# A change to a kernel

A Trainium2 kernel in raw Bass. Each change is traced through the code before it is run; then its result is given, and at the end why.

## The inputs

From the reference program:

~~~python
D_MODEL = 1024
BATCH = 1
SEQ = 512
DEPTH = 2
MLA_HEADS = 4
MLA_Q_LORA = 256
MLA_KV_LORA = 128
MLA_D_NOPE = 128
MLA_D_ROPE = 64
MLA_D_V = 128
ROPE_THETA = 10000.0
DIFF_HEADS = 4
DIFF_D_QK = 64
DIFF_D_V = 2 * DIFF_D_QK
SSD_HEADS = 16
SSD_HEAD_DIM = 64
SSD_D_INNER = SSD_HEADS * SSD_HEAD_DIM
SSD_GROUPS = 4
SSD_STATE = 128
SSD_CONV = 4
SSD_CHUNK = 128
SSD_CONV_DIM = SSD_D_INNER + 2 * SSD_GROUPS * SSD_STATE
D_MIX = MLA_HEADS * MLA_D_V + DIFF_HEADS * DIFF_D_V + SSD_D_INNER
IN_SIZES = (MLA_Q_LORA, MLA_KV_LORA, MLA_D_ROPE,
            DIFF_HEADS * 2 * DIFF_D_QK, DIFF_HEADS * 2 * DIFF_D_QK, DIFF_HEADS * DIFF_D_V,
            SSD_D_INNER, SSD_CONV_DIM, SSD_HEADS)
N_IN = sum(IN_SIZES)
MOE_GROUPS = 4
MOE_EXPERTS_PER_GROUP = 8
N_EXPERTS = MOE_GROUPS * MOE_EXPERTS_PER_GROUP
MOE_TOP_K = 2
D_EXPERT = 512
MOE_BLOCK = 128
Q_BLOCK = 128
NORM_EPS = 1e-6
SUBLN_EPS = 1e-5
kernel_name = 'hybrid_mla_diff_ssd_hmoe'
~~~

The reference program's inputs, by name, type and shape:

~~~text
x: float32 [1, 512, 1024]
c: float32 [1, 1024]
positions: int32 [1, 512]
w_ada: float32 [2, 1024, 6144]
b_ada: float32 [2, 6144]
norm1_w: float32 [2, 1024]
w_in: float32 [2, 1024, 5072]
mla_q_norm_w: float32 [2, 256]
mla_w_uq: float32 [2, 256, 768]
mla_kv_norm_w: float32 [2, 128]
mla_w_ukv: float32 [2, 128, 1024]
diff_lambda: float32 [2, 4, 64]
diff_subln_w: float32 [2, 128]
ssd_conv_w: float32 [2, 4, 2048]
ssd_conv_b: float32 [2, 2048]
ssd_dt_bias: float32 [2, 16]
ssd_a_log: float32 [2, 16]
ssd_d: float32 [2, 16]
ssd_norm_w: float32 [2, 1024]
w_out: float32 [2, 2048, 1024]
norm2_w: float32 [2, 1024]
router_w_group: float32 [2, 1024, 4]
router_b_group: float32 [2, 4]
router_w_expert: float32 [2, 1024, 32]
router_b_expert: float32 [2, 32]
exp_w_gate: float32 [2, 32, 1024, 512]
exp_w_up: float32 [2, 32, 1024, 512]
exp_w_down: float32 [2, 32, 512, 1024]
final_norm_w: float32 [1024]
~~~

## The kernel

This version passes the check below. Parts that the changes do not touch are left out, as marked.

~~~python
import math
from contextlib import ExitStack
import numpy as np
import concourse.bass as bass
from concourse import mybir
F32 = mybir.dt.float32
F32R = mybir.dt.float32r
BF16 = mybir.dt.bfloat16
I32 = mybir.dt.int32
U32 = mybir.dt.uint32
ALU = mybir.AluOpType
ACT = mybir.ActivationFunctionType
AX = mybir.AxisListType.X
P = 128
T, D, L = 512, 1024, 2
TT, KT = T // P, D // P
# ... lines 17 to 19 left out
SH, SP_, SG, SN_, SC = 16, 64, 4, 128, 4
DI = SH * SP_
# ... lines 22 to 33 left out
LANES_A, CAP_A, CAP_B, N_A = 128, 128, 32, 9
OUT_OF_RANGE = 1 << 14
NEXT_LAYER = 44
CH = 512
CHE = KT * CH
# ... lines 39 to 45 stand in the diff
R_LANES, R_CYC, R_SETS, R_THR, R_FORCE, R_KROW, R_KCOL, R_EROW, R_ECOL, R_HALF = 0, 320, 364, 460, 508, 511, 543, 544, 545, 546
R_ALL = 547
def routing_constants():
    i = np.arange(P)
    r = np.zeros((P, R_ALL), np.float32)
    r[:, 0:LANES_A] = i
    r[:, LANES_A:LANES_A + 64] = LANES_A + np.arange(64)
    r[:, LANES_A + 64:R_CYC] = LANES_A + 32 * (i // 64) + i % 32
    r[:, R_CYC:R_CYC + V_MAX] = np.arange(V_MAX)
# ... lines 55 to 58 left out
    limits[:, 0, :] = np.where(np.arange(16) < T // CAP_A, CAP_A * np.arange(16), 2 * T)
    limits[:, 1:3, :] = CAP_B * np.arange(16)
    first = -np.arange(NE, dtype=np.float32)
# ... lines 62 to 66 left out
    r[0:NE, R_EROW] = P * np.arange(NE) + 1
    r[0:NE, R_ECOL] = np.arange(NE)
    r[:, R_HALF] = (i // 32) % 2 - 2
    return r
def shape_constants():
    c = np.zeros((P, C_N), np.float32)
    i = np.arange(P)
    c[:, C_ID:C_ID + P] = np.eye(P)
# ... lines 75 to 77 left out
    c[:, C_CM + 384:C_CM + 512] = np.where(i[:, None] >= i[None, :], 0.0, NEG)
    c[:, C_D4:C_D4 + 4] = 4.0 - np.arange(4)
    c[:, C_D32:C_D32 + 32] = 32.0 - np.arange(32)
    c[:, C_E32:C_E32 + 32] = np.arange(32)
    c[:, C_K8:C_K8 + 8] = np.arange(8)
    inv = (1.0 / (np.float32(10000.0) ** (np.arange(0, DR, 2, dtype=np.float32) / np.float32(DR)))).astype(np.float32)
    c[:, C_INV] = np.tile(inv, 4)
    c[0:64, C_PH], c[64:96, C_PH], c[96:128, C_PH] = 0.25, 0.5, 0.0
# ... lines 86 to 91 stand in the diff
        pay[:, :, s, 0] = tok + 1
        pay[:, :, s, 1] = 2 * tok + s + 1
    lam = np.array([[0.8 - 0.6 * math.exp(-0.3 * l), 1.0 - (0.8 - 0.6 * math.exp(-0.3 * l)), l * NE * P] for l in range(L)], np.float32)
    eids = np.zeros((1, 48), np.int32)
    eids[0, NEXT_LAYER:NEXT_LAYER + L] = [min(l + 1, L - 1) for l in range(L)]
# ... lines 97 to 119 left out
TRN = numbered([("H", t, q) for t in range(TT) for q in range(2)] + ["P"] + [("T", m) for m in range(12)] + ["AT"])
X_UNITS = 8
CHUNKS = [("A", j) for j in range(4)] + [("I", j) for j in range(10)] + ["U"] + [("A", j) for j in range(4, 12)] \
    + [("O", j) for j in range(4)]
CHN = numbered(CHUNKS)
NCH = len(CHUNKS)
CHUNK_DMAS = {("I", 9): 3, "U": 7}
# ... lines 127 to 129 left out
def slot_count(n):
    return sum(16 * CHUNK_DMAS.get(CHUNKS[m], 1) for m in range(2, n + 1) if chunk_slot(m) == chunk_slot(n))
UNITS = 6
U_GATE, U_UP, U_SMALL, U_DOWN0, U_DOWN1, U_SMALL_DOWN = 1, 2, 3, 4, 5, 6
def hybrid_kernel(nc, x, c, positions, w_ada, b_ada, norm1_w, w_in, mla_q_norm_w, mla_w_uq, mla_kv_norm_w, mla_w_ukv,
                  diff_lambda, diff_subln_w, ssd_conv_w, ssd_conv_b, ssd_dt_bias, ssd_a_log, ssd_d, ssd_norm_w,
                  w_out, norm2_w, router_w_group, router_b_group, router_w_expert, router_b_expert,
                  exp_w_gate, exp_w_up, exp_w_down, final_norm_w,
                  k_const, k_pay, k_route, k_lam, k_eid, out, h2_rows, expert_rows, slot_table):
    with ExitStack() as ctx:
        at = {}
        def sb(name, shape, dt=F32):
            at[name] = (nc.sbuf_base + 31) // 32 * 32
            return ctx.enter_context(nc.sbuf_tensor(name, shape, dt))
        def sem(name):
            s = ctx.enter_context(nc.semaphore(name))
            layer_sems.append(s)
            return s
# ... lines 148 to 150 left out
        RING = sb("ring", [P, 2, CHE])
        OV = sb("ov", [P, 4 * CHE])
        X = sb("x_sb", [P, TT, D])
        HT = sb("ht", [P, KT, T])
        MOD = sb("mod", [P, 6, D])
        YA = sb("ya", [P, 2, NH, T])
        F = sb("f_area", [P, 6144])
        TRIG = sb("trig", [P, T])
# ... lines 159 to 164 stand in the diff
        COND = sb("cond", [P, KT])
        SM = sb("small", [P, 832])
        WDT = sb("w_dt", [P, KT, SH])
        WR = sb("w_router", [P, KT, NG + NE])
        PAY = sb("pay", [P, TT, 2, 3])
        TBI = sb("tables", [P, 5, V_MAX], I32)
        EBC = sb("small_experts", [1, 2, V_MAX], I32)
        EID = sb("eid", [1, 48], I32)
        GIDX = [sb(f"gidx{s}", [P, 1], U32) for s in range(2)]
        SIDX = sb("sidx", [P, 2], U32)
        WIDX = [sb(f"widx{k}", [P, 1], U32) for k in range(2)]
        WROW0 = sb("first_rows", [P, 1], U32)
        SLOT = [RING[:, 0, :], RING[:, 1, :]] + [OV[:, j * CHE:(j + 1) * CHE] for j in range(4)]
        def ov(at, *shape):
            n = int(np.prod(shape))
            v = OV[:, at:at + n]
            return v if len(shape) == 1 else v.rearrange("p (a b) -> p a b", a=shape[0])
        def fa(at, *shape):
            n = int(np.prod(shape))
            v = F[:, at:at + n]
            return v if len(shape) == 1 else v.rearrange("p (a b) -> p a b", a=shape[0])
        XS, Z, BTOK, BT, CT = ov(0, TT, DI), ov(4096, TT, DI), ov(8192, TT, T), ov(10240, SG, T), ov(12288, SG, T)
# ... lines 187 to 209 left out
        NW2, SNW = MOD[:, 0], MOD[:, 1]
        def rounded(name, region, first, *shape):
            return nc.alloc_sbuf_tensor_at(name, [P, *shape], F32R, offset=at[region] + 4 * first)
        def at_slot(j):
            return ("ring", j * CHE) if j < 2 else ("ov", (j - 2) * CHE)
        W_L = [rounded(f"w_low{j}", *at_slot(j), CHE) for j in range(6)]
        W_H = [rounded(f"w_high{k}", "f_area", 2048 * k, 2048) for k in range(2)]
        yaf = YA[:, :, :, :].rearrange("p a h t -> p (a h t)")
        htf = HT[:, :, :].rearrange("p k t -> p (k t)")
        HN_H, HN_L = rounded("hn_high", "ya", 0, KT, T), rounded("hn_low", "mod", 2 * D, KT, T)
        IN_H = [rounded(f"in_high{k}", "ov", 4096 + 2048 * k, 2048) for k in range(2)] + W_H[0:2]
        OUT_H = [rounded(f"out_high{k}", "ov", a, 4, CH) for k, a in enumerate((14336, 12288))]
        Y = [HT[:, 0:4], HT[:, 4:8], YA[:, 1], YA[:, 0]]
        Y_H = [rounded(f"y_high{k}", "f_area", 2048 * k, 4, T) for k in range(2)]
        Y_L = [rounded(f"y_low{k}", a, b, 4, T) for k, (a, b) in enumerate((("ht", 0), ("ht", 2048), ("ya", 2048), ("ya", 0)))]
# ... lines 225 to 227 left out
        XGB, YBB, HB = F[0:64, 4096:5120], fa(5632, 512), MOD[0:64, 0, 0:512]
# ... lines 229 to 235 left out
        SEL = CON[:, C_SEL:C_SEL + 1]
        ID, UU, SU, ONE = (CON[:, a:a + P] for a in (C_ID, C_U, C_SU, C_ONE))
        def sm(at, *shape):
            n = int(np.prod(shape))
# ... lines 240 to 242 left out
            return v
        SS, MS, RS = sm(0, TT), sm(4, TT), sm(8, TT)
        DTT, ADT, ACS, NACS, EACS, DEND, ETOT, STMP = (sm(16 + 64 * k, TT, SH) for k in range(8))
        ANEG = sm(528, SH)
        MX, NB_, SE, RR = sm(544, 4), sm(548, 4), sm(552, 4), sm(556, 4)
# ... lines 248 to 255 stand in the diff
        GL, GE, PEN = sm(608, TT, NG), sm(624, TT, NG), sm(640, TT, NG)
        LANE, CYC = sm(656, 2 * TT), sm(664, 2 * TT)
        CNT, KCOL, RANK, BSEL, LMX = (SM[0:NE, 672 + k:673 + k] for k in range(5))
        SETS, KK, NV, BS, FIRST, SBS = (SM[0:NE, 680 + 4 * k:683 + 4 * k] for k in range(6))
        PROW = sm(704, 1)
# ... lines 261 to 281 left out
        s_late = sem("s_late")
        s_route = sem("s_route")
        s_first = sem("s_first")
        s_acc = sem("s_acc")
        s_accf = [sem("s_accf0"), sem("s_accf1")]
        s_tr = sem("s_tr")
# ... lines 288 to 293 left out
        s_hr = sem("s_hr")
        s_conv = sem("s_conv")
        s_sx = sem("s_sx")
        s_dt1 = sem("s_dt1")
        s_dt2 = sem("s_dt2")
# ... lines 299 to 304 stand in the diff
        s_mx = sem("s_mx")
        s_mt = sem("s_mt")
        s_yd = sem("s_yd")
        s_st = sem("s_st")
        s_ydf = sem("s_ydf")
# ... lines 310 to 410 left out
        def tr_bank(name):
            n = TRN[name]
            return PS[2 + n % 2], s_trf[n % 2], n // 2 + 1
        def evacuated(eng, name):
            _, free, k = acc_bank(name)
            eng.wait_ge(free, k)
        def turned_out(eng, name):
            _, free, k = tr_bank(name)
            eng.wait_ge(free, k)
        def flat(v):
            return v.rearrange("p a b -> p (a b)")
# ... lines 422 to 455 left out
        def _(sp):
            sp.dma_start(CON[:, :], k_const).then_inc(s_con, 16)
# ... lines 458 to 460 left out
            sp.dma_start(SM[:, 304:816].bitcast(I32), positions.partition_broadcast(P)).then_inc(s_con, 16)
# ... lines 462 to 468 left out
            with sp.Fori(0, L) as l:
                def rows(w, o, n):
                    return w[bass.ds(l, 1), :, o:o + n].rearrange("a (k p) n -> p (a k) n", p=P)
                def load_chunk(n):
# ... lines 473 to 483 left out
                    elif name == "U":
                        uq = dst[:, 0:2048].rearrange("p (k h n) -> p k h n", k=2, h=NH)
                        for k in range(2):
                            src = mla_w_uq[bass.ds(l, 1), k * P:(k + 1) * P, :].rearrange("a p (h n) -> (a p) h n", h=NH)
                            for a, b, o in ((0, 192, 0), (192, 224, 160), (224, 256, 128)):
                                sp.dma_start(uq[:, k, :, a:b], src[:, :, o:o + b - a]).then_inc(landed, 16)
                        sp.dma_start(dst[:, 2048:3072],
                                     mla_w_ukv[bass.ds(l, 1)].rearrange("a p n -> (a p) n")).then_inc(landed, 16)
                    else:
                        j = name[1]
                        sp.dma_start(dst.rearrange("p (f n) -> p f n", f=4),
                                     w_out[bass.ds(l, 1), OUT_ROWS[j] * 512:(OUT_ROWS[j] + 1) * 512, :]
                                     .rearrange("a (f p) n -> p (a f) n", p=P)).then_inc(landed, 16)
                small = [(ROWS[R_NW1:R_NW1 + 8, :], norm1_w[bass.ds(l, 1)].rearrange("a (m p) -> (a m) p", p=P)),
                         (ROWS[R_BADA:R_BADA + 16, :], b_ada[bass.ds(l, 1), 0:2 * D].rearrange("a (m p) -> (a m) p", p=P)),
                         (ROWS[R_CW:R_CW + 64, :], ssd_conv_w[bass.ds(l, 1)].rearrange("a k (m p) -> (a k m) p", p=P)),
                         (ROWS[R_CB:R_CB + 16, :], ssd_conv_b[bass.ds(l, 1)].rearrange("a (m p) -> (a m) p", p=P)),
                         (ROWS[R_QN:R_QN + 2, :], mla_q_norm_w[bass.ds(l, 1)].rearrange("a (m p) -> (a m) p", p=P)),
                         (ROWS[R_KN:R_KN + 1, :], mla_kv_norm_w[bass.ds(l, 1)]),
                         (ROWS[R_SUB:R_SUB + 1, :], diff_subln_w[bass.ds(l, 1)]),
                         (BC[:, B_LAM:B_LAM + 256], diff_lambda[bass.ds(l, 1)].rearrange("a k d -> a (k d)").partition_broadcast(P)),
                         (WDT[:, :, :], rows(w_in, O_DT, SH)),
                         (WR[:, :, 0:NG], rows(router_w_group, 0, NG)),
                         (WR[:, :, NG:], rows(router_w_expert, 0, NE))]
                for at, n, w in ((B_DTB, SH, ssd_dt_bias), (B_ALOG, SH, ssd_a_log), (B_D, SH, ssd_d),
                                 (B_RB, NG, router_b_group), (B_RB + NG, NE, router_b_expert), (B_LI, 3, k_lam)):
                    small.append((BC[:, at:at + n], w[bass.ds(l, 1)].partition_broadcast(P)))
# ... lines 511 to 516 left out
                        load_chunk(5)
                    sp.dma_start(dst, src).then_inc(s_par if 16 * k < N_PAR else s_par2, 16)
                def load_bias(a, b):
                    sp.dma_start(MOD[:, a:b, :].rearrange("p a n -> p (a n)"),
                                 b_ada[bass.ds(l, 1), a * D:b * D].partition_broadcast(P)).then_inc(s_bada, 16)
                sp.dma_start(POSR.bitcast(I32), positions.partition_broadcast(P)).then_inc(s_pos, 16)
# ... lines 523 to 534 stand in the diff
                                 w.rearrange("a b (p k) n -> p (a b k) n", p=P)).then_inc(s_small[m], 16)
                sp.wait_ge(s_o, TT)
                sp.dma_start(routing(0, R_ALL), k_route).then_inc(s_route, 16)
                for t in range(TT):
                    sp.wait_ge(s_h2, t + 1)
                    sp.dma_start(h2_rows[t * P:(t + 1) * P, :], H2R[t % 3]).then_inc(s_h2st, 16)
# ... lines 541 to 547 left out
                with sp.Fori(0, more) as i:
                    e = [sp.value_load(EBC[0:1, s, bass.ds(i + 1, 1)], min_val=0, max_val=NE - 1) for s in range(2)]
# ... lines 550 to 558 left out
                following = sp.value_load(EID[0:1, bass.ds(l + NEXT_LAYER, 1)], min_val=0, max_val=L - 1)
                for j in range(2):
                    load_ada(bass.ds(following, 1), j)
# ... lines 562 to 567 left out
            sp.dma_start(MOD[:, 0], final_norm_w.rearrange("(a d) -> a d", a=1).partition_broadcast(P)).then_inc(s_fw, 16)
# ... lines 569 to 575 left out
        def _(pool):
            pool.wait_ge(s_con, 80)
            half = CON[:, C_HALF:C_HALF + 1]
            matrix_rows = [w.rearrange("l e (p k) n -> (l e p) (k n)", p=P) for w in (exp_w_gate, exp_w_up, exp_w_down)]
            half_rows = expert_rows.rearrange("t (h n) -> (t h) n", h=2)
            def rstd(dst, src, n, done):
                pool.tensor_tensor(dst, src, half.broadcast_to([P, n]), ALU.pow).then_inc(done, 1)
            pool.wait_ge(s_msx, 1)
            rstd(RS, MS, TT, s_rsx)
            with pool.Fori(0, L) as l:
# ... lines 586 to 616 left out
                def next_column(dst, c, i, k):
                    n = dst.shape[0]
                    pool.tensor_copy(dst, TBI[0:n, c, bass.ds(i + 1, 1)].bitcast(U32)).then_inc(s_pch, 1)
                    after(s_pch, i * 4 + (2 + k))
                def cycle(i, ahead):
# ... lines 622 to 644 left out
                    if ahead:
                        pool.tensor_copy(SIDX[:, :], TBI[:, 2:4, bass.ds(i + 1, 1)].rearrange("p a b -> p (a b)").bitcast(U32)).then_inc(s_slot, 1)
# ... lines 647 to 660 left out
        def _(act):
# ... lines 662 to 670 left out
            with act.Fori(0, L) as l:
                chain = [0]
                def link(ins):
                    chain[0] += 1
                    ins.then_inc(s_ach, 1)
                    act.wait_ge(s_ach, chain[0])
                def acc_ready(name):
                    act.wait_ge(s_acc, ACC[name] + 1)
                    return acc_bank(name)
                def tr_ready(name):
                    act.wait_ge(s_tr, TRN[name] + 1)
                    return tr_bank(name)
                for t in range(TT):
                    for q in range(2):
                        bank, free, _ = tr_ready(("H", t, q))
                        act.activation(HT[:, 4 * q:4 * q + 4, t * P:(t + 1) * P], tiles4(bank), ACT.Copy).then_inc(free, 1)
                def quarters(j):
                    bank, free, k = acc_ready(("A", j))
                    if j >= 6:
                        act.wait_ge(s_acc, ACC[("B", j - 2)] + 1)
                    elif j in (2, 3):
                        act.wait_ge(s_mcol, j - 1)
                    act.activation((ADS if j < 4 else APS)[j % 2], bank[:, :], ACT.Copy).then_inc(free, 1)
# ... lines 694 to 697 left out
                bank, free, _ = tr_ready("P")
                act.activation(COLS[:, :], bank[:, 0:R_N], ACT.Copy).then_inc(free, 1)
                quarters(3)
                def in_high(u):
# ... lines 702 to 704 left out
                    if 2 <= u < X_UNITS:
                        act.wait_ge(s_acc, ACC[("X", 2 * u - 3)] + 1)
# ... lines 707 to 710 left out
                    act.activation(in_place(u), in_half(SLOT[in_slot(u)], u), ACT.Copy).then_inc(s_inh, 1)
                act.wait_ge(s_mcol, 4)
                in_high(0)
                for k in range(KT):
                    act.wait_ge(s_hm, k + 1)
                    act.activation(HN_H[:, k, :], HT[:, k, :], ACT.Copy).then_inc(s_hnh, 1)
                in_high(1)
                for m in range(16):
                    if 1 <= m <= 12:
                        bank, free, _ = tr_ready(("T", m - 1))
                        dst = XS[:, :, (m - 1) * P:m * P] if m <= 8 else BTOK[:, :, (m - 9) * P:(m - 8) * P]
                        act.activation(dst, bank[:, :].rearrange("p (t n) -> p t n", t=TT), ACT.Copy).then_inc(free, 1)
# ... lines 723 to 735 left out
                act.activation(ANEG, BC[:, B_ALOG:B_ALOG + SH], ACT.Exp)
                link(act.activation(flat(ACS), flat(DTT), ACT.Abs))
                link(act.activation(flat(NACS), flat(ACS), ACT.Exp, scale=-1.0))
                act.activation(flat(EACS), flat(NACS), ACT.Ln, bias=1.0).then_inc(s_dt2, 1)
                act.wait_ge(s_lam, 1)
                act.activation(LT, LT, ACT.Exp).then_inc(s_dt2, 1)
                act.wait_ge(s_acs, 1)
# ... lines 743 to 750 stand in the diff
                        g = 2 * hf + q
                        link(act.activation(JSS, Z[:, cc, 256 * g:256 * g + 256], ACT.Square, accum_out=SSG[:, cc, g:g + 1]))
                    act.sem_inc(s_ssg, 1)
                def fill_out(k):
                    name, m = SSD_FILL[k]
                    bank, free, _ = acc_ready((name, m))
                    act.activation({"DQ": DQT, "DK": DKT, "DV": DVT}[name][:, m, :], bank[:, :], ACT.Copy,
                                   scale=DIFF_SCALE if name == "DQ" else 1.0).then_inc(free, 1)
                for cc in range(TT):
                    for g in range(SG):
# ... lines 761 to 790 left out
                def turned(k):
# ... lines 792 to 795 left out
                    act.activation(PT[:, 0:i + 1, i * P:(i + 1) * P],
                                   PS[6][:, 0:(i + 1) * P].rearrange("p (j q) -> p j q", j=i + 1), ACT.Copy).then_inc(s_pt, 1)
# ... lines 798 to 802 left out
                def filled(name):
# ... lines 804 to 812 left out
                    elif kind == "C" and m < 3:
                        bank, free, _ = acc_ready(name)
                        act.activation(CS[m], bank[:, :], ACT.Square).then_inc(s_csq, 1)
                        act.activation(CQT[:, m, :] if m < 2 else CKVT, bank[:, :], ACT.Copy).then_inc(free, 1)
                    elif kind == "Y":
                        bank, free, _ = acc_ready(name)
                        act.activation(HT[:, 4 * (m % 2):4 * (m % 2) + 4, m // 2 * P:(m // 2 + 1) * P], tiles4(bank), ACT.Copy).then_inc(free, 1)
                    elif kind in ("QN", "KN", "V"):
                        bank, free, _ = acc_ready(name)
                        dst = {"QN": QN, "KN": KN, "V": VT}[kind]
                        act.activation(dst[:, m, :], bank[:, :], ACT.Copy, scale=MLA_SCALE if kind == "QN" else 1.0).then_inc(free, 1)
                def inputs_high(j):
# ... lines 825 to 827 left out
                    act.activation(Y_H[j % 2][:, :, :], Y[j], ACT.Copy).then_inc(s_yh, 1)
                def out_high(v):
# ... lines 830 to 834 left out
                    act.activation(OUT_H[v % 2][:, :, :], out_half(SLOT[n % 2], v), ACT.Copy).then_inc(s_wh, 1)
# ... lines 836 to 864 left out
                def feature_major2(t):
                    act.wait_ge(s_nt, t + 1)
                    for q in range(2):
                        ins = act.activation(H2T[:, 4 * q:4 * q + 4, t * P:(t + 1) * P],
                                             PS[2 * t + q][:, :].rearrange("p (k t) -> p k t", k=4), ACT.Copy)
# ... lines 870 to 878 left out
                act.activation(flat(GE), flat(GE), ACT.Exp).then_inc(s_gf, 1)
                act.wait_ge(s_ge, 2)
                act.activation(RW, RW, ACT.Exp).then_inc(s_gf, 1)
                def rows_large(count):
                    act.wait_ge(s_xt, count)
                    act.activation(XTA[:, 0:4, :], tiles4(PS[0]), ACT.Copy)
                    act.activation(XTA[:, 4:8, :], tiles4(PS[1]), ACT.Copy).then_inc(s_xta, 1)
                def cycle(i, ahead):
# ... lines 887 to 889 left out
                    act.activation(XTB[:, :, :], PS[4][:, :].rearrange("p (k t) -> p k t", k=KT), ACT.Copy).then_inc(s_xtb, 1)
                    act.wait_ge(s_hta, i + 1)
                    act.activation(HTA[:, :, :], tiles4(PS[0]), ACT.Copy).then_inc(s_htae, 1)
# ... lines 893 to 895 left out
                    act.activation(HTB[:, :, :], PS[6][:, 0:256].rearrange("p (k t) -> p k t", k=4), ACT.Copy).then_inc(s_htbe, 1)
# ... lines 897 to 911 left out
        def _(dve):
            own = [0]
            def olink(ins):
                own[0] += 1
                ins.then_inc(s_prov, 1)
# ... lines 917 to 922 stand in the diff
            for t in range(TT):
                dve.tensor_tensor(F[:, 3 * T + t * P:3 * T + (t + 1) * P], posf[:, t * P:(t + 1) * P], ID, ALU.mult)
            olink(dve.tensor_scalar(angle, posf, CON[:, C_INV:C_INV + 1], None, ALU.mult))
            dve.tensor_reduce(POSQ, F[:, 3 * T:4 * T].rearrange("p (t q) -> p t q", t=TT), AX, ALU.add)
            olink(dve.tensor_scalar(turns, angle, 1.0 / (2 * math.pi), CON[:, C_PH:C_PH + 1], ALU.mult, ALU.add))
# ... lines 928 to 930 left out
            c2 = float(np.float32(np.round((2 * math.pi - c1) * 2 ** 22) / 2 ** 22))
# ... lines 932 to 934 left out
            olink(dve.tensor_scalar(turns[:, 0:1], CON[:, C_PH:C_PH + 1], 2 * math.pi, None, ALU.mult))
# ... lines 936 to 940 left out
            with dve.Fori(0, L) as l:
                chain = [0]
                def link(ins):
                    chain[0] += 1
                    ins.then_inc(s_dch, 1)
                    dve.wait_ge(s_dch, chain[0])
                def signal(ins, q, n=1):
                    link(ins)
                    dve.sem_inc(q, n)
                def acc_ready(name):
                    dve.wait_ge(s_acc, ACC[name] + 1)
# ... lines 952 to 954 left out
                for t in range(TT):
                    if t == 3:
                        dve.wait_ge(s_tr, TRN[("H", 0, 1)] + 1)
                    signal(dve.tensor_scalar(HR[t % 3], X[:, t, :], RS[:, t:t + 1], None, ALU.mult), s_hr)
                def ada_row(j):
                    bank, free, _ = acc_ready(("B", j))
                    row = MOD[:, j // 2, (j % 2) * CH:(j % 2 + 1) * CH]
                    signal(dve.tensor_tensor(row, bank[:, :], row, ALU.add), free)
                def in_low(u):
                    dve.wait_ge(s_inh, u + 1)
                    dve.tensor_tensor(in_half(W_L[in_slot(u)], u), in_half(SLOT[in_slot(u)], u), in_place(u).bitcast(F32),
                                      ALU.subtract).then_inc(s_inl, 1)
# ... lines 967 to 973 left out
                def normed_low(k):
                    dve.wait_ge(s_hnh, k + 1)
                    dve.tensor_tensor(HN_L[:, k, :], HT[:, k, :], HN_H[:, k, :].bitcast(F32), ALU.subtract).then_inc(s_hnl, 1)
                for k in range(KT):
                    signal(dve.tensor_scalar(HT[:, k, :], HT[:, k, :], scale[:, k:k + 1], shift[:, k:k + 1], ALU.mult, ALU.add), s_hm)
# ... lines 979 to 986 left out
                for k in range(2):
                    link(dve.tensor_tensor(LPR[:, 64 * k:64 * k + 64], lam[:, 128 * k:128 * k + 64], lam[:, 128 * k + 64:128 * k + 128], ALU.mult))
                signal(dve.tensor_reduce(LT, LPR.rearrange("p (k d) -> p k d", k=2), AX, ALU.add), s_lam)
                link(dve.tensor_scalar(PROW, CON[:, C_PART:C_PART + 1], BC[:, B_LI + 2:B_LI + 3], -1.0, ALU.add, ALU.add))
                signal(dve.tensor_scalar(WROW0[:, :], PROW, 1.0, None, ALU.add), s_first)
                for m in range(16):
                    bank, free, _ = acc_ready(("X", m))
# ... lines 994 to 1009 left out
                def per_chunk(v):
                    return v.rearrange("p (a h) -> p a h", a=1).broadcast_to([P, TT, SH])
                bank, free, _ = acc_ready("DT")
                signal(dve.tensor_tensor(DTT, bank[:, 0:TT * SH].rearrange("p (t h) -> p t h", t=TT), per_chunk(BC[:, B_DTB:B_DTB + SH]), ALU.add), free)
                dve.sem_inc(s_dt1, 1)
                dve.wait_ge(s_dt2, 1)
                link(dve.scalar_tensor_tensor(flat(DTT), flat(DTT), 0.0, flat(EACS), ALU.max, ALU.add))
                signal(dve.scalar_tensor_tensor(ADT, DTT, -1.0, per_chunk(ANEG), ALU.mult, ALU.mult), s_adt)
                dve.wait_ge(s_dt2, 2)
                link(dve.tensor_tensor(LAM, LT[:, 0:1], LT[:, 1:2], ALU.subtract))
                link(dve.tensor_tensor(LAM, LAM, BC[:, B_LI:B_LI + 1], ALU.add))
# ... lines 1021 to 1035 stand in the diff
                    return v.rearrange("p (h a) -> p h a", a=1).broadcast_to([P, n, SP_])
                def norm_chunk(cc):
                    dve.wait_ge(s_ssg, 2 * cc + 2)
                    signal(dve.tensor_scalar(MSG[:, cc, :], SSG[:, cc, :], 1.0 / 256, EPS, ALU.mult, ALU.add), s_msg)
                    dve.wait_ge(s_rsg, cc + 1)
                    for g in range(SG):
                        zg = Z[:, cc, 256 * g:256 * g + 256]
                        ins = dve.scalar_tensor_tensor(zg, zg, RSG[:, cc, g:g + 1], SNW[:, 256 * g:256 * g + 256], ALU.mult, ALU.mult)
                    signal(ins, s_ynn)
                for cc in range(TT):
                    if cc >= 1:
                        dve.wait_ge(s_st, 2 * cc)
                    link(dve.tensor_tensor(heads(XW), heads(XS[:, cc, :]), each(DTT[:, cc, :], SH), ALU.mult))
                    if cc < TT - 1:
                        link(dve.tensor_tensor(heads(XD), heads(XW), each(DEND[:, cc, :], SH), ALU.mult))
                    dve.sem_inc(s_xw, 1)
                    for g in range(SG):
                        dve.wait_ge(s_cb, cc + 1)
                        dve.wait_ge(s_mx, 4 * cc + g + 1)
                        cb = PS[4][:, g * P:(g + 1) * P].rearrange("p (a l) -> p a l", a=1).broadcast_to([P, 4, P])
                        signal(dve.tensor_tensor(MT[g % 2], MT[g % 2], cb, ALU.mult), s_mt)
# ... lines 1057 to 1069 left out
                        signal(dve.tensor_tensor(Z[:, cc, cols], YT1, Z[:, cc, cols], ALU.mult), s_yn)
# ... lines 1071 to 1103 left out
                def diff_probs(u):
# ... lines 1105 to 1111 left out
                    dve.scalar_tensor_tensor(buf[:, 0, 0:n], buf[:, 0, 0:n], RR[:, 2 * k:2 * k + 1], buf[:, 1, 0:n],
                                             ALU.mult, ALU.subtract).then_inc(s_at, 1)
# ... lines 1114 to 1128 left out
                def filled(name):
# ... lines 1130 to 1132 left out
                    elif kind == "QP":
                        bank, free, _ = acc_ready(name)
                        rotate(QP[0:64, m, :], bank, free, s_qpr, MLA_SCALE)
                    elif name == ("C", 3):
                        bank, free, _ = acc_ready(name)
                        rotate(KPE[0:64, :], bank, free, s_kpe, 1.0)
                def inputs_low(j):
                    dve.wait_ge(s_yh, j + 1)
                    dve.tensor_tensor(Y_L[j][:, :, :], Y[j], Y_H[j % 2][:, :, :].bitcast(F32), ALU.subtract).then_inc(s_yl, 1)
                def out_low(v):
                    slot = CHN[("O", v // 2)] % 2
                    dve.wait_ge(s_wh, v + 1)
                    dve.tensor_tensor(out_half(W_L[slot], v), out_half(SLOT[slot], v), OUT_H[v % 2][:, :, :].bitcast(F32), ALU.subtract).then_inc(s_wl, 1)
                dve.wait_ge(s_bada, 16)
                for u in range(UNITS_A + 4):
# ... lines 1148 to 1151 left out
                    if norm_at(u - 1):
                        h = (u - 9) // 4
                        dve.wait_ge(s_rst, h + 1)
                        signal(dve.scalar_tensor_tensor(YA[:, 1, h, :], PS[7][:, :], SUBW, RSB, ALU.mult, ALU.mult), s_ya)
# ... lines 1156 to 1159 left out
                    if u == 6:
                        dve.wait_ge(s_crs, 1)
                        dve.wait_ge(s_acc, ACC[("SQ", 0)] + 1)
# ... lines 1163 to 1166 left out
                        signal(ins, s_cn)
                    if u == 7:
                        dve.wait_ge(s_crs, 2)
                        evacuated(dve, ("C", 2))
                        signal(dve.scalar_tensor_tensor(CKVT, CKVT, COLS[:, R_KN:R_KN + 1], CS[2], ALU.mult, ALU.mult), s_cn)
                    for name in fills(u - 1):
                        filled(name)
                    if values_at(u) and u >= 22:
                        h = (u - 22) // 4
                        dve.wait_ge(s_pv, NH + h + 1)
                        signal(dve.tensor_copy(YA[:, 0, h, :], PS[7][:, :]), s_ya)
                    if u == 33:
                        inputs_low(0)
# ... lines 1180 to 1185 stand in the diff
                    out_low(2 * j + 1)
                    if j < 3:
                        inputs_low(j + 1)
                def residual(t):
                    if t >= 3:
# ... lines 1191 to 1196 left out
                    signal(dve.tensor_tensor(X[:, t, :], X[:, t, :], H2R[t % 3], ALU.add), s_xr)
                def norm2(t):
                    dve.wait_ge(s_ss2, t + 1)
                    signal(dve.tensor_scalar(MS[:, t:t + 1], SS[:, t:t + 1], 1.0 / D, EPS, ALU.mult, ALU.add), s_ms)
                    dve.wait_ge(s_rs, t + 1)
                    link(dve.scalar_tensor_tensor(H2R[t % 3], X[:, t, :], RS[:, t:t + 1], MOD[:, 4], ALU.mult, ALU.mult))
                    signal(dve.tensor_tensor(H2R[t % 3], H2R[t % 3], MOD[:, 3], ALU.add), s_h2)
# ... lines 1204 to 1212 left out
                def per_token(v, n):
                    return v.rearrange("p (t a) -> p t a", a=1).broadcast_to([P, TT, n])
                def per_entry(v, n):
                    return v.rearrange("p (a e) -> p a e", a=1).broadcast_to([P, TT, n])
# ... lines 1217 to 1222 left out
                first_of_max(PEN, GL, RM, CON[:, C_D4:C_D4 + 4], NG)
                signal(dve.tensor_tensor(GE, GL, per_token(RM, NG), ALU.subtract), s_ge)
                link(dve.tensor_scalar(flat(PEN), flat(PEN), -1.0, -NEG, ALU.add, ALU.mult))
                by_group = lambda v: v.rearrange("p t (g e) -> p (t g) e", g=NG)
                link(dve.tensor_tensor(by_group(LM), by_group(EL),
                                       flat(PEN).rearrange("p (a b) -> p a b", b=1).broadcast_to([P, TT * NG, NE_G]), ALU.add))
                first_of_max(OH1, LM, R1, CON[:, C_D32:C_D32 + 32], NE)
                link(dve.scalar_tensor_tensor(flat(LM), flat(OH1), 2 * NEG, flat(LM), ALU.mult, ALU.add))
                first_of_max(OH2, LM, R2, CON[:, C_D32:C_D32 + 32], NE)
                signal(dve.tensor_tensor(RW, R2, R1, ALU.subtract), s_ge)
                signal(dve.tensor_tensor(MM, OH1, OH2, ALU.add), s_oh)
# ... lines 1234 to 1322 left out
                def cycle(i):
                    dve.wait_ge(s_gs, i + 1)
                    dve.wait_ge(s_unit, i * UNITS + U_UP)
                    dve.scalar_tensor_tensor(GSA, PS[3][:, :], WA[:, bass.ds(i, 1)], GSA, ALU.mult, ALU.mult).then_inc(s_ha, 1)
                    dve.wait_ge(s_gsb, i + 1)
                    dve.scalar_tensor_tensor(HB, PS[5][0:64, :], WB[:, bass.ds(i, 1)], HB, ALU.mult, ALU.mult).then_inc(s_hb, 1)
# ... lines 1329 to 1355 left out
        def _(pe):
            pe.wait_ge(s_con, 80)
            pe.transpose(PS[2][:, 0:KT], CROW, ID[0:KT, 0:KT]).then_inc(s_pro, 1)
            pe.wait_ge(s_proa, 2)
            ln = dict(start=True, stop=True)
            with pe.Fori(0, L) as l:
# ... lines 1362 to 1378 left out
                def tile_of(v, t):
                    return v[:, t * P:(t + 1) * P]
# ... lines 1381 to 1384 left out
                def ada(j):
# ... lines 1386 to 1391 left out
                    ins.then_inc(s_acc, 1)
                def ada_sum(j):
                    bank = begin(("B", j))
                    pe.wait_ge(s_mrow, j + 1)
                    pe.matmul(bank[:, :], SEL.broadcast_to([P, P]), APS[j % 2], **ln).then_inc(s_acc, 1)
                def project(name, lhs, rhs):
# ... lines 1398 to 1401 left out
                    ins.then_inc(s_acc, 1)
# ... lines 1403 to 1424 left out
                pe.transpose(bank[:, 0:R_N], ROWS, ID[0:R_N, 0:R_N]).then_inc(s_tr, 1)
# ... lines 1426 to 1428 left out
                def token_major(m):
# ... lines 1430 to 1432 left out
                    turn(bank, [tile_of(src, t) for t in range(TT)], s_tr)
# ... lines 1434 to 1437 left out
                for m in range(16):
# ... lines 1439 to 1442 left out
                    for k in range(KT):
                        if m == 0:
                            pe.wait_ge(s_hnl, k + 1)
                        ins = three(bank[:, :], k, tile_of(w_h[:, k, :], m % 2), tile_of(w_l[:, k, :], m % 2), HN_H[:, k, :], HN_L[:, k, :])
                    ins.then_inc(s_acc, 1)
                    if 1 <= m <= 12:
                        token_major(m - 1)
                for u in range(X_UNITS, X_UNITS + 4):
# ... lines 1451 to 1453 left out
                    for t in range(TT):
                        if c and not half:
                            pe.wait_ge(s_zf, t + 1)
                        for k in range(4):
                            at = 4 * half + k
                            ins = three(PS[4 + t][:, :], at, tile_of(HN_H[:, at, :], t), tile_of(HN_L[:, at, :], t), w_h[:, k, :], w_l[:, k, :])
# ... lines 1460 to 1466 left out
                for t in range(TT):
                    for k in range(KT):
                        ins = pe.matmul(bank[:, t * SH:(t + 1) * SH], tile_of(HT[:, k, :], t), WDT[:, k, :], start=(k == 0), stop=(k == KT - 1))
                ins.then_inc(s_acc, 1)
                bank = begin("AC")
                pe.wait_ge(s_adt, 1)
# ... lines 1473 to 1490 stand in the diff
                    if g % 2 == 0 and cc + hf:
                        pe.wait_ge(s_ydf, 2 * cc + hf)
                    for h in range(4):
                        at = (4 * (g % 2) + h) * SP_
                        ins = pe.matmul(PS[5][:, at:at + SP_], MT[g % 2][:, h, :], XW[:, (4 * g + h) * SP_:(4 * g + h + 1) * SP_], **ln)
# ... lines 1496 to 1499 left out
                    if cc:
                        if g % 2 == 0:
                            pe.wait_ge(s_ste, 2 * (cc - 1) + hf + 1)
                        ins = pe.matmul(PS[6][:, half], tile_of(CT[:, g, :], cc), ST[:, cols], **ln)
                        if last and cc == TT - 1:
                            ins.then_inc(s_st, 1)
                    if cc < TT - 1:
                        if g % 2 == 0 and cc + hf:
                            pe.wait_ge(s_ste, 2 * cc + hf)
                        ins = pe.matmul(PS[7][:, half], tile_of(BTOK[:, cc, :], g), XD[:, cols], **ln)
# ... lines 1510 to 1521 left out
                for cc in range(TT):
                    if cc:
                        pe.wait_ge(s_mt, 4 * cc)
                    for g in range(SG):
                        ins = pe.matmul(tile_of(PS[4], g), tile_of(BT[:, g, :], cc), tile_of(CT[:, g, :], cc), **ln)
                    ins.then_inc(s_cb, 1)
                    decay_rows(cc, 0)
                    decay_rows(cc, 1)
                    fill(SSD_FILL[3 * cc])
                    pe.wait_ge(s_xw, cc + 1)
                    for g in range(SG):
                        ssd_group(cc, g)
                        if g < 2:
                            decay_rows(cc, g + 2)
# ... lines 1536 to 1561 left out
                def mla_scores(u):
# ... lines 1563 to 1576 left out
                    pe.matmul(tile_of(out_, i), CMB[:, :], IDB[:, :], start=False, stop=True).then_inc(s_sc, 1)
                def latent(name):
# ... lines 1579 to 1590 left out
                    else:
                        bank = begin(name)
                        pe.matmul(bank[:, :].rearrange("p (h n) -> p h n", h=NH), tile_of(CKVT, h), ukv[:, :, P:2 * P], **ln).then_inc(s_acc, 1)
                def latent_down(m, first):
# ... lines 1595 to 1598 left out
                    if not first:
                        ins.then_inc(s_acc, 1)
                def square_sums(name, parts):
# ... lines 1602 to 1604 left out
                    ins.then_inc(s_acc, 1)
# ... lines 1606 to 1627 left out
                for u in range(UNITS_A + 4):
# ... lines 1629 to 1632 left out
                    if norm_at(u):
# ... lines 1634 to 1636 left out
                        pe.matmul(bank[:, :], ONE, SQB, **ln).then_inc(s_acc, 1)
# ... lines 1638 to 1801 left out
~~~

## The check

Each version is built for the chip and then run in the instruction-level simulator with its race detector on. The run must end, and the outputs must be finite and agree with the reference within bounds. A version can fail by a data race, a semaphore race, a deadlock, NaN or inf, wrong values, a read of memory that it has not written, or a refusal by the build. The simulator fills memory that was never written with NaN and refuses most reads of bytes that still belong to an earlier tile.

## Change 1, to the kernel above

~~~diff
--- before.py
+++ after.py
@@ -39,7 +39,8 @@
 C_ID, C_U, C_SU, C_ONE, C_CM = 0, 128, 256, 384, 512
 C_D4, C_D32, C_E32, C_K8, C_INV, C_PH, C_HALF, C_SEL = 1024, 1028, 1060, 1092, 1100, 1101, 1102, 1103
 C_PART = 1104
-C_N = 1106
+C_GRP, C_HEAD = 1106, 1122
+C_N = 1126
 B_DTB, B_ALOG, B_D, B_RB, B_LAM, B_LI = 0, 16, 32, 48, 84, 340
 B_N = 343
 R_CW, R_CB, R_QN, R_KN, R_SUB, R_NW1, R_BADA, R_N = 0, 64, 80, 82, 83, 84, 92, 108
@@ -86,6 +87,8 @@
     c[:, C_HALF] = -0.5
     c[::32, C_SEL] = 1.0
     c[:, C_PART] = i
+    c[:, C_GRP:C_GRP + 16] = (i[:, None] % 64) // 4 == np.arange(16)
+    c[:, C_HEAD:C_HEAD + 4] = i[:, None] % 4 == np.arange(4)
     pay = np.zeros((P, TT, 2, 3), np.float32)
     tok = np.arange(TT)[None, :] * P + i[:, None]
     for s in range(2):
@@ -159,6 +162,7 @@
         CON = sb("con", [P, C_N])
         IDB = sb("ident_bf", [P, P], BF16)
         CMB = sb("causal_bf", [P, P], BF16)
+        GSEL = sb("group_sel", [P, 16], F32R)
         BC = sb("bc", [P, B_N])
         COLS = sb("cols", [P, R_N])
         MCOL = sb("mod_cols", [P, 2 * KT])
@@ -248,8 +252,8 @@
         LAM, LT, SUBW = sm(560, 1), sm(561, 2), sm(563, 1)
         SSG, MSG, RSG = (sm(768 + 16 * k, TT, SG) for k in range(3))
         POSQ = sm(816, TT)
-        ACST = F[0:TT * SH, 5376:5504]
-        LPR = F[:, 5120:5248]
+        LPR = ACHL = F[:, 5120:5248]
+        ACH, DECAY = rounded("acs_high", "f_area", 5120, TT * SH), rounded("decay_rows", "mod", 0, 4, P)
         ROWS = F[0:R_N, 5504:5632]
         CROW = F[0:KT, 4096:4224]
         RM, RV, RP_, RW, R1, R2, R3, R4 = (sm(576 + 4 * k, TT) for k in range(8))
@@ -299,6 +303,7 @@
         s_lam = sem("s_lam")
         s_adt = sem("s_adt")
         s_acs = sem("s_acs")
+        s_achl = sem("s_achl")
         s_dec = sem("s_dec")
         s_xw = sem("s_xw")
         s_cb = sem("s_cb")
@@ -523,12 +528,13 @@
                 for n in range(6, 8):
                     load_chunk(n)
                 sp.wait_ge(s_mcol, 4)
-                sp.dma_start(NW2, norm2_w[bass.ds(l, 1)].partition_broadcast(P)).then_inc(s_late, 16)
                 sp.dma_start(SNW, ssd_norm_w[bass.ds(l, 1)].partition_broadcast(P)).then_inc(s_late, 16)
                 for n in range(8, NCH):
                     load_chunk(n)
                     if n == CHN[("I", 7)]:
                         load_bias(2, 6)
+                    if CHUNKS[n] == "U":
+                        sp.dma_start(NW2, norm2_w[bass.ds(l, 1)].partition_broadcast(P)).then_inc(s_late, 16)
                 def load_small(m, e):
                     w = (exp_w_gate, exp_w_gate, exp_w_up, exp_w_up, exp_w_down, exp_w_down)[m][bass.ds(l, 1), bass.ds(e, 1)]
                     sp.dma_start(SMALL_SLOTS[m].rearrange("p (k n) -> p k n", k=KT if m < 4 else 4),
@@ -743,8 +749,6 @@
                 act.activation(flat(EACS), flat(ACS), ACT.Exp)
                 act.activation(flat(DEND), flat(STMP), ACT.Exp)
                 act.activation(flat(ETOT), flat(ETOT), ACT.Exp).then_inc(s_dec, 1)
-                bank, free, _ = tr_ready("AT")
-                act.activation(ACST, bank[0:TT * SH, 0:P], ACT.Copy).then_inc(free, 1)
                 def squares(cc, hf):
                     act.wait_ge(s_yn, 2 * cc + hf + 1)
                     for q in range(2):
@@ -917,6 +921,7 @@
                 dve.wait_ge(s_prov, own[0])
             dve.wait_ge(s_con, 80)
             dve.tensor_copy(IDB[:, :], ID)
+            dve.tensor_copy(GSEL[:, :], CON[:, C_GRP:C_GRP + 16])
             dve.tensor_scalar(CMB[:, :], UU, -1.0, -NEG, ALU.add, ALU.mult)
             angle, turns, posf = F[:, 0:T], F[:, T:2 * T], F[:, 2 * T:3 * T]
             olink(dve.tensor_copy(posf, SM[:, 304:816].bitcast(I32)))
@@ -1021,15 +1026,21 @@
                 link(dve.tensor_tensor(SUBW, COLS[:, R_SUB:R_SUB + 1], BC[:, B_LI + 1:B_LI + 2], ALU.mult))
                 bank, free, _ = acc_ready("AC")
                 cs, tot = bank[:, 0:TT * SH], bank[:, TT * SH:2 * TT * SH]
-                link(dve.tensor_copy(flat(ACS), cs))
+                dve.tensor_copy(flat(ACS), cs)
+                link(dve.tensor_copy(ACH[:, :], cs))
+                signal(dve.tensor_tensor(ACHL[:, TT * SH:], flat(ACS), ACHL[:, 0:TT * SH], ALU.subtract), s_achl)
                 dve.tensor_scalar(flat(NACS), cs, -1.0, None, ALU.mult)
                 dve.tensor_tensor(flat(STMP), tot, flat(ACS), ALU.subtract)
                 signal(dve.tensor_copy(flat(ETOT), tot), free)
                 dve.sem_inc(s_acs, 1)
+                bank, free, _ = tr_bank("AT")
+                dve.wait_ge(s_tr, TRN["AT"] + 1)
+                signal(dve.tensor_tensor(DECAY[:, :, :], bank[:, 0:P].rearrange("p (a l) -> p a l", a=1).broadcast_to([P, 4, P]),
+                                         CON[:, C_HEAD:C_HEAD + 4].rearrange("p (h a) -> p h a", a=1).broadcast_to([P, 4, P]), ALU.mult), free)
                 dve.wait_ge(s_dec, 1)
                 turned_out(dve, ("T", 10))
                 turned_out(dve, ("T", 11))
-                dve.wait_ge(s_late, 32)
+                dve.wait_ge(s_late, 16)
                 def heads(v, n=SH):
                     return v.rearrange("p (h d) -> p h d", h=n)
                 def each(v, n):
@@ -1180,6 +1191,7 @@
                         out_low(0)
                 out_low(1)
                 inputs_low(1)
+                dve.wait_ge(s_late, 32)
                 link(dve.scalar_tensor_tensor(MOD[:, 4], MOD[:, 4], 1.0, NW2, ALU.add, ALU.mult))
                 for j in range(1, 4):
                     out_low(2 * j)
@@ -1473,18 +1485,16 @@
                 pe.matmul(bank[:, 0:TT * SH], UU, flat(ADT), **ln)
                 pe.matmul(bank[:, TT * SH:2 * TT * SH], ONE, flat(ADT), **ln).then_inc(s_acc, 1)
                 bank = begin_tr("AT")
-                pe.wait_ge(s_acs, 1)
-                pe.transpose(bank[0:TT * SH, 0:P], flat(ACS), ID).then_inc(s_tr, 1)
+                pe.wait_ge(s_achl, 1)
+                pe.transpose(bank[:, 0:P], ACHL, ID).then_inc(s_tr, 1)
                 turned_out(pe, "AT")
                 pe.wait_ge(s_sx, 16)
                 def decay_rows(cc, g):
                     bank = begin(("R", cc, g))
                     pe.matmul(bank[:, :], IDB[:, :], CMB[:, :].rearrange("p (a l) -> p a l", a=1).broadcast_to([P, 4, P]), start=True, stop=False)
-                    for h in range(4):
-                        j = cc * SH + 4 * g + h
-                        ins = pe.matmul(tile_of(bank, h), ID[0:TT * SH, j:j + 1].broadcast_to([TT * SH, P]), ACST,
-                                        start=False, stop=(h == 3))
-                    ins.then_inc(s_acc, 1)
+                    n = SG * cc + g
+                    pe.matmul(bank[:, :], GSEL[:, n:n + 1].broadcast_to([P, P]), DECAY[:, :, :].rearrange("p h l -> p (h l)"),
+                              start=False, stop=True).then_inc(s_acc, 1)
                 def ssd_group(cc, g):
                     hf = g // 2
                     pe.wait_ge(s_mt, 4 * cc + g + 1)
~~~

### Trace

**Step 1. The diff, hunk by hunk.**
- Constants: `C_GRP` 1106..1121 and `C_HEAD` 1122..1125; `C_N` 1106 to 1126.
- `shape_constants`: fills both column sets.
- New SBUF tensor `GSEL` [128,16] F32R.
- `ACST` goes; `ACHL` shares `LPR`'s F[:,5120:5248]; `ACH` is an F32R name at F 5120, 64 columns; `DECAY` is an F32R name at MOD element 0, 4x128.
- New semaphore `s_achl`.
- SP: the `NW2` load moves from after `s_mcol` 4 to after chunk "U"; both loads still add 16 to `s_late`.
- ACT: the evacuation of "AT" is removed.
- DVE prologue: `GSEL` copy.
- DVE: `ACH`, low half, `s_achl`, then `DECAY` from the "AT" bank; `s_late` wait 32 becomes 16.
- DVE: `s_late` 32 is now awaited before `NW2` is read.
- PE: transpose of `ACHL`; one F32R matmul replaces four per `decay_rows`.

**Step 2. Constants and space.** 1106+16 = 1122 and 1122+4 = 1126, so the columns fit exactly. `CON` grows from 4424 to 4504 bytes, which with 32-byte alignment is 4448 to 4512, and `GSEL` adds 64. Growth is 128 bytes per partition; the total cannot be formed from the printed lines.

**Step 3. Does the selection algebra give the old values?** The old row was j = 16cc+4g+h. The transpose puts the high part of column j on partition j and the low part on 64+j. `GSEL[p,n]` is 1 where (p%64)//4 = n, with n = 4cc+g; `DECAY[p,h,l]` keeps bank[p,l] where p%4 = h.
- cc=0, g=0: n=0, partitions 0..3 and 64..67; block h takes p=h and p=64+h, which is j=h.
- cc=2, g=1: n=9, partitions 36..39 and 100..103; old j = 36+h.
- cc=3, g=3: n=15, partitions 60..63 and 124..127; old j = 60+h.

Each block sums high plus low of exactly one j. The 0/1 factors are exact, the high part is already F32R, and the low part loses only its own rounding. The values agree.

**Step 4. Are the new operands legal?** `DECAY`'s tensor_tensor has one PSUM input and one SBUF input, all starting at partition 0. The matmul output is 512 fp32, one bank. The group opens with the bf16 mask matmul, `start=True`, over all 512 columns, and the second has `start=False` on the same columns, so it accumulates. Both F32R operands are written through F32R names by DVE. A zero-step stationary was already used with `SEL.broadcast_to`. The transpose is fp32 with fp32 `ID`, 128x128 into `bank[:, 0:P]`.

**Step 5. Is the DVE chain ordered?** `dve.tensor_copy(flat(ACS), cs)` carries no increment; then `link(dve.tensor_copy(ACH[:, :], cs))` waits for the second copy. The subtract reads `ACS` and F 5120..5183. Could `ACS` be stale? The Trainium skill's VectorE page reports that one intervening DVE op removes the stale read; here the intervening op is also waited on, and the queue is strict FIFO. `ACH` itself is directly linked. `signal` waits for the subtract before `sem_inc(s_achl)`, so PE's `wait_ge(s_achl, 1)` sees both halves. `ACS` for ACT is covered by `s_acs` afterwards.

**Step 6. Does F 5120..5247 hold something live?** `LPR` was written and reduced on DVE, with `signal(..., s_lam)` before. Later users: DVE stays behind its own `wait_ge(s_tr, TRN["AT"] + 1)`, so it cannot overwrite before the transpose has read. ACT loses its "AT" wait; its next F writers in the SSD part depend on ("R",...) banks, which PE issues after `turned_out(pe, "AT")`. The old `ACST` columns have no reader left. Names aliasing this area in lines 187 to 235 are not all printed.

**Step 7. The "AT" semaphore handover.** `TRN`: H 0..7, P 8, T 9..20, AT 21. So AT uses PS[3], `s_trf[1]`, k = 11. The indices 1,3,...,19 give ten ACT increments; the eleventh is now DVE's. Can DVE's increment stand in for an ACT one? T10 is index 19, k = 10, in the same bank; PE must have that bank freed before AT (`begin_tr`'s body is unprinted), and DVE increments only after `s_tr` for AT. Then `turned_out(dve, ("T", 10))` needs 10 with 11 present, and T11 needs `s_trf[0]` = 11, untouched. PE reads `DECAY` only after 11, and `signal` waited for its write.

**Step 8. Does the new DVE wait close a cycle?** DVE waits for AT's transpose. PE needs `s_achl`, given earlier by DVE, and bank PS[3], given by ACT's T10 evacuation in its m loop. The AC bank's `free` and `s_acs` are given before the wait. No cycle.

**Step 9. `GSEL`.** It is written in the DVE prologue after `s_con` 80; PE's first read follows `s_achl`, a much later DVE increment in the same FIFO. Later olinks in the prologue wait past it.

**Step 10. MOD row 0 under `DECAY`.** It occupies MOD[:,0,0:512]. `HN_L` starts at 2*D, `SNW` is row 1, and `load_bias(2,6)` writes rows 2..5. Formerly `NW2` could be written from `s_mcol` 4 onward and lived until its use, so no other owner sits in that interval. `HB` comes later in the layer and the final norm load after the loop.

**Step 11. Can the moved `NW2` DMA land while PE reads `DECAY`?** It is issued after `load_chunk` of "U", n = 14. The ring has two slots by then (`CHN[...] % 2`), so U replaces n = 12, ("I",8). By the input sizes, X takes I0..3, Z I4..5, DQ/DK/DV I6..8, and I9, with three DMAs, the latents. `SSD_FILL` has three entries per chunk, so I8's last use looks like one of the last fills in cc = 3. `decay_rows(3, 3)` comes at g = 1, and remaining fills stand after that `if`, in left-out lines. TensorE matmuls complete in program order, so a fill issued behind it covers the read. The slot wait in lines 473 to 483 and the fill positions are not printed.

**Step 12. One semaphore, two DMAs.** Could `s_late` >= 16 be met by parts of both loads? `NW2` is issued only after the DV fills of the SSD loop, which stand behind `ssd_group` calls needing `s_xw` and `s_mt`, both given by DVE after its wait for 16. So only `SNW`'s increments exist then. The wait for 32 precedes the `NW2` read, and SP reaches U well before, since `uq` is needed in the attention units. No hang.

**Step 13. Weighing.** No fault is established. The riskiest access is the `NW2` write over `DECAY`; `if CHUNKS[n] == "U":` after `load_chunk(n)` closes it, provided U's slot wait covers the last DV fill. If that failed, it would be a data race. The forecast is a pass.

Verdict before the run: it passes the check (chance of passing: 82 in 100).

### Result

The version read memory that it had not written, or went out of bounds.

~~~text
RuntimeError: Attempt to read data for sbuf tensor f_area (id: 12) accessed memory that's potentially conflicting with
  - acs_high_69 (line 216, 
~~~

## Trying a fix

The message says a read through `f_area` touches bytes that still belong to `acs_high_69`; it is cut after "(line 216, ". Change 1 makes `ACHL` a plain view of `F` at 5120..5247 and `ACH` a separate F32R name over its first 64 columns. `link(dve.tensor_copy(ACH[:, :], cs))` writes those columns under `acs_high`, and the subtract then reads them as `ACHL[:, 0:TT * SH]`, under `f_area`. Time order is sound; the owner is wrong. The printed code reads rounded bytes through their own name, as `HN_H[:, k, :].bitcast(F32)`. Bitcasting only the subtract operand would leave `pe.transpose(bank[:, 0:P], ACHL, ID)` reading both halves through `F`. The repair gives all 128 columns one owner for writes and reads. `DECAY` and `GSEL` already keep one name each.

~~~diff
--- before.py
+++ after.py
@@ -253,6 +253,6 @@
         SSG, MSG, RSG = (sm(768 + 16 * k, TT, SG) for k in range(3))
         POSQ = sm(816, TT)
-        LPR = ACHL = F[:, 5120:5248]
-        ACH, DECAY = rounded("acs_high", "f_area", 5120, TT * SH), rounded("decay_rows", "mod", 0, 4, P)
+        LPR = F[:, 5120:5248]
+        ACHL, DECAY = rounded("acs_high_low", "f_area", 5120, 2 * TT * SH), rounded("decay_rows", "mod", 0, 4, P)
         ROWS = F[0:R_N, 5504:5632]
         CROW = F[0:KT, 4096:4224]
@@ -1028,6 +1028,6 @@
                 cs, tot = bank[:, 0:TT * SH], bank[:, TT * SH:2 * TT * SH]
                 dve.tensor_copy(flat(ACS), cs)
-                link(dve.tensor_copy(ACH[:, :], cs))
-                signal(dve.tensor_tensor(ACHL[:, TT * SH:], flat(ACS), ACHL[:, 0:TT * SH], ALU.subtract), s_achl)
+                link(dve.tensor_copy(ACHL[:, 0:TT * SH], cs))
+                signal(dve.tensor_tensor(ACHL[:, TT * SH:2 * TT * SH], flat(ACS), ACHL[:, 0:TT * SH].bitcast(F32), ALU.subtract), s_achl)
                 dve.tensor_scalar(flat(NACS), cs, -1.0, None, ALU.mult)
                 dve.tensor_tensor(flat(STMP), tot, flat(ACS), ALU.subtract)
@@ -1487,5 +1487,5 @@
                 bank = begin_tr("AT")
                 pe.wait_ge(s_achl, 1)
-                pe.transpose(bank[:, 0:P], ACHL, ID).then_inc(s_tr, 1)
+                pe.transpose(bank[:, 0:P], ACHL[:, :].bitcast(F32), ID).then_inc(s_tr, 1)
                 turned_out(pe, "AT")
                 pe.wait_ge(s_sx, 16)
~~~

Both halves are now written and read under one name, and `LPR` is written through `F` before its reduction in each layer. No space, semaphore or wait changes. The low half is rounded at the subtract instead of first at `DECAY`, so the values should stay within bounds. The new risk is the build's view of a bitcast transpose operand. Beyond it stand accesses the first run never reached, chiefly the `NW2` write over `DECAY`, whose slot wait is unprinted. A pass is the likelier outcome. Chance of passing: 80 in 100.

The patched version passed the check.

The run confirms that one F32R name for all 128 columns satisfies the check, and that the `NW2` load over `DECAY` raised no objection; no chip ran it. The patch quiets the check: bytes, engines and waits stay as they were, except that the low half is now rounded at the subtract and not first at `DECAY`. It gives up no overlap and no part of the change. The hunks were tested only together.

## Why change 1 failed

The deciding rule stands under "The check": most reads of bytes that still belong to an earlier tile are refused, whatever the semaphores say. Before the change `ACST` was one `F` slice, written by ACT and read by PE under that name.

Only the checker objects. By `offset=at[region] + 4 * first` the addresses are equal, and the waits order every read, so a chip would read the bytes just written (not run).

The trace in hindsight. Step 5 went wrong. It saw that the subtract "reads `ACS` and F 5120..5183" and answered with "`ACH` itself is directly linked". That proves time order only, and so does its claim that the wait on `s_achl` "sees both halves". It assumed that a write under `ACH` counts as a write for a read through `F`.

Step 1 had already noted both facts: `ACHL` shares F[:,5120:5248], and `ACH` is "an F32R name at F 5120". Step 6 asked whether other data lived there, and deferred to unprinted aliases while the conflicting alias stood in the diff. Step 13 inherits the miss: the access it ranked riskiest, the `NW2` load over `DECAY`, is unchanged in the patched version, which passed.

The comparison was at hand in `Y_H[j % 2][:, :, :].bitcast(F32)` and `OUT_H[v % 2][:, :, :].bitcast(F32)`, each a read of the high part under the F32R name that wrote it. With the check's stated refusal, it predicts this failure on every schedule.

The recounts of steps 2, 3 and 7 hold.

To carry over. When a change places a new named tensor over part of an existing one, check for each read that the bytes were last written under the name that reads them; a semaphore between the two does not satisfy this simulator's ownership check.
